# A change to a kernel

A Trainium2 kernel in Tile. Each change is traced through the code before it is run; then its result is given, and at the end why.

## The inputs

From the reference program:

~~~python
D_MODEL = 1024
BATCH = 1
SEQ = 1024
DEPTH = 1
DEC_BATCH = 8
DEC_SEQ = 8
PAST_LEN = 8192
PAGE_SIZE = 128
N_META = 16
D_RNN = D_MODEL
LRU_BLOCKS = 8
LRU_BLOCK = D_RNN // LRU_BLOCKS
CONV_W = 4
LRU_C = 8.0
HG_HEADS = 8
HG_DK = 128
HG_DV = D_MODEL // HG_HEADS
D_HG_K = HG_HEADS * HG_DK
D_HG_V = HG_HEADS * HG_DV
HG_CHUNK = 32
D_FF = 4 * D_MODEL
EPS = 1e-6
COL_WIDTHS = (D_RNN, D_RNN, D_HG_K, D_HG_K, D_HG_V, D_HG_V, D_MODEL, D_MODEL)
D_IN = D_RNN * 2 + D_HG_K * 2 + D_HG_V * 2 + D_MODEL * 2
kernel_name = 'hybrid_rglru_hgrn2_meta_decode_step'
_drawn_inputs = setup_inputs
def setup_inputs(seed: int = 0) -> dict:
    key = jax.random.key(seed)
    ks = jax.random.split(key, 24)
    nrm = jax.random.normal
    f32 = jnp.float32
    u = jax.random.uniform(ks[13], (DEPTH, D_RNN), f32, 0.9, 0.999) ** (1.0 / LRU_C)
    return {
        'x_prompt': nrm(ks[0], (BATCH, SEQ, D_MODEL), f32),
        'x_sample': nrm(ks[1], (DEC_BATCH, DEC_SEQ, D_MODEL), f32),
        'state_conv': nrm(ks[2], (DEPTH, DEC_BATCH, CONV_W - 1, D_RNN), f32),
        'state_rglru': nrm(ks[3], (DEPTH, DEC_BATCH, D_RNN), f32),
        'state_hgrn': 0.5 * nrm(ks[4], (DEPTH, DEC_BATCH, HG_HEADS, HG_DK, HG_DV), f32),
        'meta_tokens': nrm(ks[5], (N_META, D_MODEL), f32),
        'norm_gains': 1.0 + 0.05 * nrm(ks[6], (DEPTH, 4, D_MODEL), f32),
        'w_in': nrm(ks[7], (DEPTH, D_MODEL, D_IN), f32) * D_MODEL ** -0.5,
        'conv_w': nrm(ks[8], (DEPTH, CONV_W, D_RNN), f32) * CONV_W ** -0.5,
        'conv_b': 0.02 * nrm(ks[9], (DEPTH, D_RNN), f32),
        'rg_w': nrm(ks[10], (DEPTH, LRU_BLOCKS, LRU_BLOCK, LRU_BLOCK), f32) * LRU_BLOCK ** -0.5,
        'rg_b': 0.02 * nrm(ks[11], (DEPTH, D_RNN), f32),
        'ig_w': nrm(ks[12], (DEPTH, LRU_BLOCKS, LRU_BLOCK, LRU_BLOCK), f32) * LRU_BLOCK ** -0.5,
        'ig_b': 0.02 * nrm(ks[14], (DEPTH, D_RNN), f32),
        'lru_lambda': jnp.log(u) - jnp.log1p(-u),
        'hgrn_lb': 0.5 * nrm(ks[15], (DEPTH + 1, D_HG_K), f32),
        'hgrn_gnorm': 1.0 + 0.05 * nrm(ks[16], (DEPTH, D_HG_V), f32),
        'w_branch_a': nrm(ks[17], (DEPTH, D_RNN, D_MODEL), f32) * D_RNN ** -0.5,
        'w_branch_b': nrm(ks[18], (DEPTH, D_HG_V, D_MODEL), f32) * D_HG_V ** -0.5,
        'w_out': nrm(ks[19], (DEPTH, D_MODEL, D_MODEL), f32) * D_MODEL ** -0.5,
        'w_up': nrm(ks[20], (DEPTH, D_MODEL, D_FF), f32) * D_MODEL ** -0.5,
        'w_down': nrm(ks[21], (DEPTH, D_FF, D_MODEL), f32) * D_FF ** -0.5,
    }
def setup_inputs(seed=0):
    import zlib
    import numpy as np
    out = dict(_drawn_inputs(seed))
    spreads = {}
    factors = {'rg_b': 8.0, 'ig_b': 8.0}
    for name, (base, spread) in spreads.items():
        noise = np.random.default_rng([zlib.crc32(name.encode()), seed]).standard_normal(out[name].shape)
        drawn = base * np.exp(spread * noise) if base else spread * noise
        out[name] = __import__('jax').numpy.asarray(drawn.astype(out[name].dtype))
    for name, factor in factors.items():
        out[name] = (out[name] * factor).astype(out[name].dtype)
    return out
~~~

## The kernel

This version passes the check below. Parts that the changes do not touch are left out, as marked.

~~~python
import math
from contextlib import ExitStack
import concourse.bass as bass
from concourse import mybir
from concourse._compat import with_exitstack
F32 = mybir.dt.float32
F16 = mybir.dt.float16
U8 = mybir.dt.uint8
AF = mybir.ActivationFunctionType
OP = mybir.AluOpType
PSUM = bass.MemoryType.PSUM
DRAM = bass.MemoryType.DRAM
P = 128
D = 1024
KT = 8
NM = 16
NP_ = 1024
NPR = NM + NP_
NB = 8
LS = 8
T = NPR + NB * LS
TO = T - NM
UW = 3 + NPR + NB * (3 + LS)
CW = UW - 3
FF = 4096
NG = 4
EPS = 1e-6
# ... lines 28 to 34 stand in the diff
GS = math.sqrt(2.0 / math.pi)
CH1 = [(0, 384), (384, 768), (768, 1104)]
CH2 = [(0, 384), (384, 768), (768, 1088)]
CHU = [(0, 376), (376, 752), (752, 1128)]
(P_CW, P_CB, P_RB, P_IB, P_LAM, P_LB0, P_LB1, P_GN, P_G0, P_G1, P_G2, P_G3) = (
    0, 4, 5, 6, 7, 8, 9, 10, 11, 12, 13, 14)
NPAR = 15
@with_exitstack
def layer_kernel(ctx, tc, xT, w_in, w_a, w_b, w_o, w_up, w_dn, gw, par, sconv, slru, shg,
                 cident, cmask, crow, yT, o_conv, o_h, o_sp, o_ss):
    nc = tc.nc
# ... lines 46 to 53 stand in the diff
        cnt[0] += 1
        return f"{s}_{cnt[0]}"
    def bank(shape=None):
        return psh.tile([P, 512], F32, tag="h", name=nm("ph"))
    def split(src, hi, lo, scale):
        ACT.activation(hi, src, AF.Copy, scale=scale)
        DVE.scalar_tensor_tensor(lo, src, scale, hi, op0=OP.mult, op1=OP.subtract)
    slabs = []
    for h in range(8):
        slabs += [w_in[i + h] for i in (24, 16, 40, 32, 0, 8)]
    slabs += [w_in[48], w_in[56], w_in[49], w_in[57], w_a[0], w_a[1], w_b[0], w_b[1]]
# ... lines 65 to 73 stand in the diff
    wctx = ExitStack()
    wpool = [wctx.enter_context(tc.tile_pool(name="whl", bufs=4, side="right"))]
    def w_dma():
        i = state["dma"]
        if i >= len(slabs):
            return
        state["dma"] += 1
        t = wst.tile([P, KT, P], F32, tag="ws", name=nm("ws"))
        nc.sync.dma_start(t, slabs[i])
        wtiles[i] = t
    def w_hi():
        i = state["prep"]
        if i >= len(slabs):
            return
        state["prep"] += 1
        while state["dma"] < min(i + 2, len(slabs)):
            w_dma()
        src = wtiles[i]
        pool = wpool[0]
        hi = pool.tile([P, KT, P], F16, tag="wh", name=nm("wh"))
        lo = pool.tile([P, KT, P], F16, tag="wl", name=nm("wl"))
        ACT.activation(hi, src, AF.Copy, scale=SW)
        wtiles[i] = (hi, lo)
        wlo.append((lo, src, hi))
    def w_lo():
# ... lines 99 to 104 stand in the diff
    def w_get():
        i = state["get"]
        state["get"] += 1
        while state["prep"] <= i:
# ... lines 109 to 115 stand in the diff
        for i, s in enumerate(starts):
            PE.matmul(ps[:, i:i + 1], sq[:, s:s + P], ones, start=True, stop=True)
    def rs_pow(ps, n, pool, bias):
        st = pool.tile([P, n], F32, tag="st", name=nm("st"))
        DVE.tensor_scalar(st, ps[:, :n], bias, None, op0=OP.add)
        rs = pool.tile([P, n], F32, tag="rs", name=nm("rs"))
        POOL.tensor_tensor(rs, st, mhalf[:, :n], op=OP.pow)
        return rs
    def rs_stats(sq, starts, pool, bias):
        ps = bank()
        rs_mm(sq, starts, ps)
        return rs_pow(ps, len(starts), pool, bias)
    def rs_bcast(rs, items, ps):
        for i, skip, n, off in items:
            PE.matmul(ps[:, off:off + n], rs[:, i:i + 1].to_broadcast([P, P]), ident[:, skip:skip + n],
                      start=True, stop=True)
    def chunk_tiles(w):
        starts, items = [], []
        o = 0
        while o < w:
            n = min(P, w - o)
            s = o if n == P else w - P
            items.append((len(starts), P - n, n, o))
            starts.append(s)
            o += n
        return starts, items
    class BG:
        def __init__(self):
            self.q = []
            self.wait = 0.0
        def add(self, g):
            self.q.append(g)
        def advance(self):
            try:
                r = next(self.q[0])
                self.wait += 1.0 if r is None else r
            except StopIteration:
                self.q.pop(0)
        def step(self, rate=1.0):
            self.wait -= rate
            while self.q and self.wait <= 0:
                self.advance()
            if not self.q:
                self.wait = 0.0
        def drain(self, left=0):
            while len(self.q) > left:
                self.advance()
            self.wait = max(self.wait, 0.0)
# ... lines 164 to 171 left out
    def dchunk(wt, bh, bl, c0, c1, evac, tk=tick):
        wh, wl = wt
        ps = psd.tile([P, 512], F32, tag="d", name=nm("pd"))
        w = c1 - c0
        for k in range(KT):
            PE.matmul(ps[:, :w], wh[:, k, :], bh[:, k, c0:c1], start=(k == 0), stop=False)
            PE.matmul(ps[:, :w], wh[:, k, :], bl[:, k, c0:c1], start=False, stop=False)
            PE.matmul(ps[:, :w], wl[:, k, :], bh[:, k, c0:c1], start=False, stop=(k == KT - 1))
            if k == 3:
                w_lo()
                tk()
        evac(c0, c1, ps[:, :w])
        tk()
    def dense(bh, bl, chunks, evac, tk=tick, limit=10 ** 9):
        wt = w_get()
        for n, (c0, c1) in enumerate(chunks):
            if n == 1:
                prep_ahead(limit)
            dchunk(wt, bh, bl, c0, c1, evac, tk)
    p1ctx = ExitStack()
    p1 = p1ctx.enter_context(tc.tile_pool(name="p1", bufs=1))
# ... lines 193 to 200 left out
        c0, c1 = CH1[n]
# ... lines 202 to 220 left out
    def norm_rs(n):
        starts, items = chunk_tiles(CH1[n][1] - CH1[n][0])
        nst[n] = rs_stats(nst[n], starts, p1, D * EPS)
    def norm_xn(n):
        c0, c1 = CH1[n]
        w = c1 - c0
        starts, items = chunk_tiles(w)
        ps = bank()
        rs_bcast(nst[n], items, ps)
        def lo(k):
            eng = POOL if k in (1, 4, 6) else DVE
            eng.tensor_tensor(xl[:, k, c0:c1], xs[n, k // 2][:, k % 2, :], xh[:, k, c0:c1], op=OP.subtract)
        for k in range(KT):
# ... lines 234 to 236 left out
            if k:
                lo(k - 1)
        lo(KT - 1)
    pt = cst.tile([P, NPAR, 8], F32, name="par")
    nc.scalar.dma_start(pt, par)
    ident = cst.tile([P, P], F32, name="ident")
    nc.sync.dma_start(ident, cident)
    ones = cst.tile([P, 1], F32, name="ones")
    DVE.memset(ones, 1.0)
    warm = cst.tile([P, 1], F32, name="warm")
    x_load(0)
    ACT.activation(warm, ones, AF.Exp)
    w_dma()
    w_dma()
    x_load(1)
    x_load(2)
    lmf = p1.tile([P, 8, 64], F32, tag="uh", name="lmf")
    nc.sync.dma_start(lmf, cmask)
    mhalf = cst.tile([P, 9], F32, name="mhalf")
    DVE.memset(mhalf, -0.5)
    g0 = cst.tile([P, 8], F32, name="g0")
# ... lines 258 to 264 stand in the diff
    nhk = cst.tile([P, 8], F32, name="nhk")
    n4sp = cst.tile([P, 8], F32, name="n4sp")
    p2sp = cst.tile([P, 8], F32, name="p2sp")
    rbh = cst.tile([P, 8], F32, name="rbh")
    ibh = cst.tile([P, 8], F32, name="ibh")
    gnp = cst.tile([P, 8], F32, name="gnp")
# ... lines 271 to 277 stand in the diff
    DVE.tensor_tensor(t[0], l0, l1, op=OP.max)
    DVE.tensor_tensor(t[1], l0, t[0], op=OP.subtract)
    DVE.tensor_tensor(t[2], l1, t[0], op=OP.subtract)
    ACT.activation(t[3], t[1], AF.Exp)
    ACT.activation(t[4], t[2], AF.Exp)
    DVE.tensor_tensor(t[5], t[3], t[4], op=OP.add)
    DVE.reciprocal(t[5], t[5])
    DVE.tensor_tensor(t[6], t[3], t[5], op=OP.mult)
    DVE.tensor_scalar(hl, t[6], -0.5, 0.5, op0=OP.mult, op1=OP.add)
    DVE.tensor_scalar(hp, t[6], 0.5, 0.5, op0=OP.mult, op1=OP.add)
    DVE.tensor_scalar(hk, hl, SKR, None, op0=OP.mult)
    DVE.tensor_scalar(nhk, hl, -SKR, None, op0=OP.mult)
    lam = pt[:, P_LAM, :]
    ACT.activation(t[7], lam, AF.Abs)
    ACT.activation(t[8], t[7], AF.Exp, scale=-1.0)
    w_prep()
    norm_xn(0)
    norm_sq(1)
    def params2():
        DVE.tensor_scalar(t[9], t[8], 2.0, None, op0=OP.add)
        DVE.reciprocal(t[9], t[9])
        DVE.tensor_tensor(t[9], t[8], t[9], op=OP.mult)
        DVE.tensor_tensor(t[10], t[9], t[9], op=OP.mult)
        NS = 9
        DVE.memset(t[11], 1.0 / (2 * NS + 1))
        for i in range(NS - 1, -1, -1):
            DVE.tensor_tensor(t[11], t[11], t[10], op=OP.mult)
            DVE.tensor_scalar(t[11], t[11], 1.0 / (2 * i + 1), None, op0=OP.add)
        DVE.tensor_tensor(t[11], t[11], t[9], op=OP.mult)
        DVE.tensor_scalar(t[0], lam, -1.0, 0.0, op0=OP.mult, op1=OP.max)
        DVE.scalar_tensor_tensor(t[0], t[11], 2.0, t[0], op0=OP.mult, op1=OP.add)
        DVE.tensor_scalar(n4sp, t[0], -4.0, None, op0=OP.mult)
        DVE.tensor_scalar(p2sp, t[0], 2.0, None, op0=OP.mult)
        DVE.tensor_scalar(rbh, pt[:, P_RB, :], 0.5, None, op0=OP.mult)
# ... lines 312 to 326 stand in the diff
    HZh = p1.tile([P, 2, T], F16, name="HZh")
    HZl = p1.tile([P, 2, T], F16, name="HZl")
    def setup2():
        nc.scalar.dma_start(rowm, crow)
        nc.scalar.dma_start(sconv_t, sconv)
        nc.scalar.dma_start(slru_t, slru)
        POOL.tensor_copy(lm, lmf)
        POOL.memset(HZh[:, 1, :], 0.0)
        POOL.memset(HZl[:, 1, :], 0.0)
    def lru(h, up, gm):
        c1 = p1.tile([P, CW], F32, tag="uc", name=nm("uc"))
        gws = p1.tile([P, 2, P], F32, tag="gws", name=nm("gws"))
        nc.sync.dma_start(gws, gw[h])
        ACT.activation(c1, up[:, 0:CW], AF.Identity, scale=pt[:, P_CW, h:h + 1], bias=pt[:, P_CB, h:h + 1])
        yield
        for k in range(1, 4):
            DVE.scalar_tensor_tensor(c1, up[:, k:k + CW], pt[:, P_CW + k, h:h + 1], c1, op0=OP.mult, op1=OP.add)
            yield
        POOL.tensor_copy(convout[:, h, 0, :], up[:, NPR:NPR + 3])
        POOL.tensor_copy(convout[:, h, 1:, :], up[:, NPR + 3:].rearrange("p (b s) -> p b s", s=11)[:, :, 8:])
        gwh = p1.tile([P, 2, P], F16, tag="gwh", name=nm("gwh"))
# ... lines 348 to 350 left out
        ACT.activation(gwh, gws, AF.Copy, scale=SW)
        ACT.activation(uh, c1, AF.Copy, scale=SY)
        yield
        DVE.scalar_tensor_tensor(gwl, gws, SW, gwh, op0=OP.mult, op1=OP.subtract)
        DVE.scalar_tensor_tensor(ul, c1, SY, uh, op0=OP.mult, op1=OP.subtract)
        yield 2
        th = []
        for i, bb in ((0, rbh), (1, ibh)):
            tt = p1.tile([P, CW], F32, tag=f"th{i}", name=nm("th"))
# ... lines 360 to 372 left out
        DVE.scalar_tensor_tensor(c1, th[1], 1.0, c1, op0=OP.add, op1=OP.mult)
        yield
        ACT.activation(m, m, AF.Sqrt, scale=0.25)
        yield 2
        DVE.scalar_tensor_tensor(m, a, 1.0, m, op0=OP.add, op1=OP.mult)
# ... lines 378 to 380 left out
        DVE.tensor_tensor(b, m, c1, op=OP.mult)
# ... lines 382 to 385 left out
        DVE.tensor_tensor(bf, bf, tm, op=OP.add)
        DVE.memset(af, 0.0)
        yield
        hh = th[1]
        DVE.tensor_tensor_scan(hh, a, b, 0.0, op0=OP.mult, op1=OP.add)
# ... lines 391 to 398 left out
        DVE.tensor_tensor(ysv, hv, gsv, op=OP.mult)
# ... lines 400 to 408 left out
    def hgrn(h, Q, ZZ, F, V, sg):
# ... lines 410 to 432 left out
        for c0 in (0, 4, 8):
# ... lines 434 to 487 left out
        for c0 in (0, 4, 8):
# ... lines 489 to 493 left out
            ACT.activation(Kt[:rows, c0:c0 + n, :], ps[:rows, :n * P].rearrange("p (c k) -> p c k", k=P), AF.Copy,
                           scale=1.0 if c0 < 8 else 1.0 / SKR)
# ... lines 496 to 502 left out
        for c0 in (0, 4):
# ... lines 504 to 514 left out
        ps = bank()
# ... lines 516 to 534 left out
        for c0 in (0, 4, 8):
# ... lines 536 to 554 left out
        rs = rs_stats(sq, starts, p1, P * EPS * OK2 * OK2)
# ... lines 556 to 558 left out
        for c0 in (0, 4, 8):
# ... lines 560 to 574 left out
    def ev_f(h, F, ZZ):
        def f(c0, c1, ps):
            wd = c1 - c0
            t1 = pz.tile([P, 384], F32, tag="et", name=nm("et"))
            ACT.activation(t1[:, :wd], ps, AF.Tanh, scale=0.5 / KAP)
            ACT.activation(F[:, c0:c1], t1[:, :wd], AF.Identity, scale=hl[:, h:h + 1], bias=hp[:, h:h + 1])
            ACT.activation(ZZ[:, 1, c0:c1], t1[:, :wd], AF.Identity, scale=nhk[:, h:h + 1], bias=hk[:, h:h + 1])
        return f
    def ev_silu(dst):
        def f(c0, c1, ps):
            wd = c1 - c0
            t1 = pz.tile([P, 384], F32, tag="et", name=nm("et"))
            ACT.activation(t1[:, :wd], ps, AF.Tanh, scale=0.5 / KAP)
            DVE.scalar_tensor_tensor(dst[:, c0:c1], t1[:, :wd], 1.0, ps, op0=OP.add, op1=OP.mult)
        return f
    def ev_u(up, sv):
        def f(c0, c1, ps):
            if c1 <= NPR:
                ACT.activation(up[:, 3 + c0:3 + c1], ps, AF.Copy, scale=1.0 / KAP)
            else:
                ACT.activation(up[:, 3 + c0:3 + NPR], ps[:, :NPR - c0], AF.Copy, scale=1.0 / KAP)
                ACT.activation(sv[:, :, 3:11], ps[:, NPR - c0:].rearrange("p (b s) -> p b s", s=8), AF.Copy,
                               scale=1.0 / KAP)
        return f
    def ev_g(gm):
        def f(c0, c1, ps):
            wd = c1 - c0
            t1 = pz.tile([P, 384], F32, tag="et", name=nm("et"))
            ACT.activation(t1[:, :wd], ps, AF.Square, scale=1.0 / KAP)
            DVE.scalar_tensor_tensor(t1[:, :wd], t1[:, :wd], 1.0 / GC, ps, op0=OP.add, op1=OP.mult)
            ACT.activation(t1[:, :wd], t1[:, :wd], AF.Tanh, scale=GS * GC / KAP)
            DVE.scalar_tensor_tensor(gm[:, c0:c1], t1[:, :wd], 1.0, ps, op0=OP.add, op1=OP.mult)
        return f
    for h in range(8):
        bgB.drain(1)
        F = pe.tile([P, T], F32, tag="F", name=nm("F"))
        ZZ = pz.tile([P, 2, T], F32, tag="ZZ", name=nm("ZZ"))
        if h == 0:
            Q = p1.tile([P, T], F32, tag="Q", name=nm("Q"))
            sg = pe.tile([P, T], F32, tag="sg", name=nm("sg"))
            ws, evs = [], [ev_f(h, F, ZZ), ev_silu(Q), ev_silu(sg)]
            for n, (c0, c1) in enumerate(CH1):
                for i in range(3):
# ... lines 618 to 621 left out
                    if n < 2 and i == 2:
                        hk_ = [0]
                        def half():
# ... lines 625 to 637 left out
        else:
            dense(xh, xl, CH1, ev_f(h, F, ZZ))
            Q = p1.tile([P, T], F32, tag="Q", name=nm("Q"))
# ... lines 641 to 646 left out
        for c0 in (0, 4, 8):
# ... lines 648 to 659 left out
            ACT.activation(V[:rows, c0:c0 + n, :], ps[:rows, :n * P].rearrange("p (c v) -> p c v", v=P), AF.Copy,
                           scale=1.0 / KAP)
# ... lines 662 to 666 left out
        up = pe.tile([P, UW], F32, tag="up", name=nm("up"))
        POOL.memset(up[:, 0:3], 0.0)
        sv = up[:, NPR + 3:].rearrange("p (b s) -> p b s", s=11)
        POOL.tensor_copy(sv[:, :, 0:3], sconv_t[:, h, :, :])
        dense(xh, xl, CH1, ev_u(up, sv))
        bgA.drain()
        gm = pe.tile([P, T], F32, tag="gm", name=nm("gm"))
        bgA.add(lru(h, up, gm))
        dense(xh, xl, CH1, ev_g(gm))
    KM = SY * SW
    xoh, xol = xh[:, :, NM:], xl[:, :, NM:]
    def ev_m(dst):
        def f(c0, c1, ps):
            ACT.activation(dst[:, c0:c1], ps, AF.Tanh, scale=0.5 / KAP)
        return f
    tha, thb = {}, {}
    for j, d, tag in ((0, tha, "up"), (0, thb, "gm"), (1, tha, "sg"), (1, thb, "F")):
        d[j] = pe.tile([P, TO], F32, tag=tag, name=nm("tm"))
        dense(xoh, xol, CH2, ev_m(d[j]))
    bgA.drain()
    bgB.drain()
# ... lines 688 to 694 stand in the diff
    q1 = q1ctx.enter_context(tc.tile_pool(name="q1", bufs=1, reuse_waits="tile"))
    ya, yb = [], []
    for lst, src in ((ya, ya_d), (yb, yb_d)):
        for h in range(8):
            yt = q1.tile([P, 2, TO], F16, name=nm("y"))
            nc.gpsimd.dma_start(yt, src[h])
            lst.append(yt)
    class YV:
        def __init__(self, lst, i):
            self.lst, self.i = lst, i
        def __getitem__(self, key):
            _, k, c = key
            return self.lst[k][:, self.i, c]
    def ev_a(j):
        def f(c0, c1, ps):
            a = tha[j][:, c0:c1]
            DVE.scalar_tensor_tensor(a, a, 1.0, ps, op0=OP.add, op1=OP.mult)
        return f
    def ev_b(j):
        def f(c0, c1, ps):
            a, b = tha[j][:, c0:c1], thb[j][:, c0:c1]
            DVE.scalar_tensor_tensor(b, b, 1.0, ps, op0=OP.add, op1=OP.mult)
            DVE.tensor_tensor(a, a, b, op=OP.add)
            split(a, mh[:, j, c0:c1], ml[:, j, c0:c1], 0.5 * SY / KM)
        return f
    for j in (0, 1):
        dense(YV(ya, 0), YV(ya, 1), CH2, ev_a(j))
    for j in (0, 1):
        dense(YV(yb, 0), YV(yb, 1), CH2, ev_b(j))
    for j in range(2, 8):
        tha[j] = pe.tile([P, TO], F32, tag="up", name=nm("tha"))
        dense(xoh, xol, CH2, ev_m(tha[j]))
        dense(YV(ya, 0), YV(ya, 1), CH2, ev_a(j))
        thb[j] = pe.tile([P, TO], F32, tag="gm", name=nm("thb"))
        dense(xoh, xol, CH2, ev_m(thb[j]))
        dense(YV(yb, 0), YV(yb, 1), CH2, ev_b(j), limit=80)
# ... lines 731 to 867 stand in the diff
    import concourse.bacc as _bacc
    import concourse.tile as _tile
    from concourse import mybir as _mybir
    from concourse.bass_utils import run_bass_kernel_spmd as _run
    I = {k: np.asarray(v) for k, v in inputs.items()}
    def slab(w):
        k, m = w.shape
        return np.ascontiguousarray(w.reshape(k // 128, 128, m // 128, 128).transpose(2, 1, 0, 3))
    def feat(a):
# ... lines 877 to 883 stand in the diff
        I["hgrn_gnorm"], I["norm_gains"][0]], axis=0)
    par = feat(vecs.reshape(NPAR, 8, 128).transpose(2, 0, 1))
    sconv = feat(I["state_conv"][0].reshape(8, 3, 8, 128).transpose(3, 2, 0, 1))
    slru = feat(I["state_rglru"][0].reshape(8, 8, 128).transpose(2, 1, 0))
    shg = feat(I["state_hgrn"][0].transpose(1, 2, 0, 3))
    cident = np.eye(128, dtype=np.float32)
    cmask = np.zeros((128, 8, 64), np.float32)
    s = np.arange(128)[:, None]
    jj = np.arange(64)[None, :]
    for li in range(7):
        L = 2 ** li
        tt = (jj // L) * 2 * L + L + jj % L
        cmask[:, li, :] = (s // (2 * L) == tt // (2 * L)) & (s % (2 * L) < L)
    cmask[:8, 7, :8] = 1
    crow = np.zeros((128, 9), np.float32)
    crow[:16, 0] = 1.0
    for b in range(8):
# ... lines 901 to 907 stand in the diff
        "yT": (128, 8, TO), "o_conv": (128, 8, 9, 3), "o_h": (128, 8, 9), "o_sp": (8, 128, 128),
        "o_ss": (8, 128, 8, 128),
    }
    nc = _bacc.Bacc("TRN2", target_bir_lowering=False, num_devices=1)
    args = {}
    for k, a in arrays.items():
        args[k] = nc.dram_tensor("in_" + k, a.shape, _mybir.dt.from_np(a.dtype), kind="ExternalInput").ap()
    for k, shp in outs.items():
# ... lines 916 to 918 left out
    r = _run(nc, [{"in_" + k: a for k, a in arrays.items()}], core_ids=[0]).results[0]
    y = r["out_yT"].transpose(2, 1, 0).reshape(TO, 1024)
    cv = r["out_o_conv"].transpose(2, 3, 1, 0).reshape(9, 3, 1024)
    ho = r["out_o_h"].transpose(2, 1, 0).reshape(9, 1024)
    c = np.ascontiguousarray
    return (c(y[:1024].reshape(1, 1024, 1024)), c(y[1024:].reshape(8, 8, 1024)),
            c(cv[:1].reshape(1, 1, 3, 1024)), c(ho[:1].reshape(1, 1, 1024)),
            c(r["out_o_sp"].reshape(1, 1, 8, 128, 128)),
            c(cv[1:].reshape(1, 8, 3, 1024)), c(ho[1:].reshape(1, 8, 1024)),
            c(r["out_o_ss"].transpose(2, 0, 1, 3).reshape(1, 8, 8, 128, 128)))
~~~

## The check

Each version is built for the chip and then run in the instruction-level simulator with its race detector on. The run must end, and the outputs must be finite and agree with the reference within bounds. A version can fail by a data race, a semaphore race, a deadlock, NaN or inf, wrong values, a read of memory that it has not written, or a refusal by the build. The simulator fills memory that was never written with NaN and refuses most reads of bytes that still belong to an earlier tile. Tile gives a tile its slot at its first write; tiles of one tag take their slots in the order in which the code first writes them, while other ready work may be reordered; a deadlock over slots is found when the kernel is built. The race detector takes semaphore waits and drains, with what follows from them, as order. Queue order serves between TensorE's matmuls and transposes, except in the row-tile case below; on another engine it does not order a compute instruction's write after an earlier compute instruction's read, whatever the distance. It also counts as data races, when nothing orders them, two engines on one PSUM bank and 32-partition quadrant, reads included; two matmuls from different row tiles of one tiling mode into one bank and quadrant; and two Pool instructions in which different Q7 cores both read or both write the same 16 partitions, the cores being counted from each operand's start partition. A wait on an engine's compute instruction covers its earlier compute instructions. Most reads of SBUF or PSUM bytes last written under another tensor's name are refused, padding included.

## Change 1, to the kernel above

~~~diff
--- before.py
+++ after.py
@@ -28,7 +28,10 @@
 SX = 2.0 ** 8
 SW = 2.0 ** 11
 SY = 2.0 ** 6
-SA = 2.0 ** 4
+SA = 2.0 ** 2
+SX4 = 2.0 ** 6
+SW4 = 2.0 ** 10
+LCH = [(0, 272), (272, 144), (416, 128)]
 SKR = 2.0 ** 12
 KAP = SX * SW
 GC = 0.044715
@@ -46,8 +49,9 @@
     ACT, DVE, POOL, PE = nc.scalar, nc.vector, nc.gpsimd, nc.tensor
     cst = ctx.enter_context(tc.tile_pool(name="cst", bufs=1))
     wst = ctx.enter_context(tc.tile_pool(name="wst", bufs=2))
-    psd = ctx.enter_context(tc.tile_pool(name="psd", bufs=4, space=PSUM))
-    psh = ctx.enter_context(tc.tile_pool(name="psh", bufs=4, space=PSUM))
+    psum_ctx = ExitStack()
+    psd = psum_ctx.enter_context(tc.tile_pool(name="psd", bufs=4, space=PSUM))
+    psh = psum_ctx.enter_context(tc.tile_pool(name="psh", bufs=4, space=PSUM))
     dram = ctx.enter_context(tc.tile_pool(name="dram", bufs=1, space=DRAM))
     cnt = [0]
     def nm(s):
@@ -65,9 +69,6 @@
     for j in range(2, 8):
         slabs += [w_in[48 + j], w_a[j], w_in[56 + j], w_b[j]]
     slabs += [w_o[j] for j in range(8)]
-    for g in range(NG):
-        slabs += [w_up[g * 8 + j] for j in range(8)]
-        slabs += [w_dn[g, j] for j in range(8)]
     state = {"dma": 0, "prep": 0, "get": 0}
     wtiles = {}
     wlo = []
@@ -99,6 +100,17 @@
         while wlo:
             lo, src, hi = wlo.pop(0)
             DVE.scalar_tensor_tensor(lo, src, SW, hi, op0=OP.mult, op1=OP.subtract)
+    def w_load():
+        if state["dma"] <= state["prep"] + 1 and state["dma"] < len(slabs):
+            w_dma()
+    def w_get_into(dst):
+        i = state["prep"]
+        state["prep"] += 1
+        state["get"] += 1
+        while state["dma"] <= i:
+            w_dma()
+        src = wtiles.pop(i)
+        split(src, dst[0], dst[1], SW)
     def w_prep():
         w_hi()
         w_lo()
@@ -109,7 +121,8 @@
             w_prep()
         w_lo()
         return wtiles.pop(i)
-    xn_pool = ctx.enter_context(tc.tile_pool(name="xn", bufs=1))
+    xnctx = ExitStack()
+    xn_pool = xnctx.enter_context(tc.tile_pool(name="xn", bufs=1))
     xh = xn_pool.tile([P, KT, T], F16, name="xh")
     xl = xn_pool.tile([P, KT, T], F16, name="xl")
     def rs_mm(sq, starts, ps):
@@ -258,7 +271,7 @@
     DVE.tensor_scalar(g0, pt[:, P_G0, :], SX * math.sqrt(D), None, op0=OP.mult)
     norm_sq(0)
     norm_rs(0)
-    tmp8 = cst.tile([P, 12, 8], F32, name="tmp8")
+    tmp8 = p1.tile([P, 12, 8], F32, name="tmp8")
     hl = cst.tile([P, 8], F32, name="hl")
     hp = cst.tile([P, 8], F32, name="hp")
     hk = cst.tile([P, 8], F32, name="hk")
@@ -271,7 +284,7 @@
     g1 = cst.tile([P, 8], F32, name="g1")
     g2 = cst.tile([P, 8], F32, name="g2")
     g3 = cst.tile([P, 8], F32, name="g3")
-    identk = cst.tile([P, P], F32, name="identk")
+    identk = p1.tile([P, P], F32, name="identk")
     OK2 = 2.0 * KAP
     l0, l1 = pt[:, P_LB0, :], pt[:, P_LB1, :]
     t = [tmp8[:, i, :] for i in range(12)]
@@ -312,15 +325,15 @@
         DVE.tensor_scalar(ibh, pt[:, P_IB, :], 0.5, None, op0=OP.mult)
         DVE.tensor_scalar(gnp, pt[:, P_GN, :], math.sqrt(P) / OK2, None, op0=OP.mult)
         DVE.tensor_scalar(g1, pt[:, P_G1, :], math.sqrt(D), None, op0=OP.mult)
-        DVE.tensor_scalar(g2, pt[:, P_G2, :], SX * math.sqrt(D), None, op0=OP.mult)
+        DVE.tensor_scalar(g2, pt[:, P_G2, :], SX4 * math.sqrt(D), None, op0=OP.mult)
         DVE.tensor_scalar(g3, pt[:, P_G3, :], math.sqrt(D), None, op0=OP.mult)
         DVE.tensor_scalar(identk, ident, 1.0 / SKR, None, op0=OP.mult)
-    lm = cst.tile([P, 8, 64], U8, name="lm")
-    rowm = cst.tile([P, 9], F32, name="rowm")
-    sconv_t = cst.tile([P, 8, NB, 3], F32, name="sconv")
-    slru_t = cst.tile([P, 8, NB], F32, name="slru")
-    convout = cst.tile([P, 8, 9, 3], F32, name="convout")
-    hout = cst.tile([P, 8, 9], F32, name="hout")
+    lm = p1.tile([P, 8, 64], U8, name="lm")
+    rowm = p1.tile([P, 9], F32, name="rowm")
+    sconv_t = p1.tile([P, 8, NB, 3], F32, name="sconv")
+    slru_t = p1.tile([P, 8, NB], F32, name="slru")
+    convout = p1.tile([P, 8, 9, 3], F32, name="convout")
+    hout = p1.tile([P, 8, 9], F32, name="hout")
     ya_d = [dram.tile([P, 2, TO], F16, name=f"yad{h}") for h in range(8)]
     yb_d = [dram.tile([P, 2, TO], F16, name=f"ybd{h}") for h in range(8)]
     A = p1.tile([P, 9, P], F32, name="A")
@@ -688,7 +701,8 @@
     nc.sync.dma_start(o_conv, convout)
     nc.sync.dma_start(o_h, hout)
     p1ctx.close()
-    mxp = ctx.enter_context(tc.tile_pool(name="mx", bufs=1, reuse_waits="tile"))
+    mxctx = ExitStack()
+    mxp = mxctx.enter_context(tc.tile_pool(name="mx", bufs=1, reuse_waits="tile"))
     mh = mxp.tile([P, KT, TO], F16, name="mh")
     ml = mxp.tile([P, KT, TO], F16, name="ml")
     q1ctx = ExitStack()
@@ -731,137 +745,334 @@
     q1ctx.close()
     pectx.close()
     wctx.close()
-    wpool[0] = ctx.enter_context(tc.tile_pool(name="whl2", bufs=10, side="right", reuse_waits="tile"))
-    x2p = ctx.enter_context(tc.tile_pool(name="x2p", bufs=1, reuse_waits="tile"))
-    x2 = x2p.tile([P, KT, TO], F32, name="x2")
-    hh_, hl_ = xh[:, :, :TO], xl[:, :, :TO]
-    np_ctx = ExitStack()
-    n1 = np_ctx.enter_context(tc.tile_pool(name="n1", bufs=2, reuse_waits="tile"))
-    n3 = np_ctx.enter_context(tc.tile_pool(name="n3", bufs=3, reuse_waits="tile"))
-    def sumsq(acc, j, src, w):
-        if j == 0:
-            ACT.activation(acc[:, :w], src, AF.Square)
+    psum_ctx.close()
+    pq = ctx.enter_context(tc.tile_pool(name="pq", bufs=8, space=PSUM, reuse_waits="tile"))
+    ctx.enter_context(tc.manual_schedule(engines={mybir.EngineType.PE}))
+    def qbank():
+        return pq.tile([P, 512], F32, tag="q", name=nm("q"))
+    HW = TO // 2
+    CQ = HW // 2
+    ep = ctx.enter_context(tc.tile_pool(name="ep", bufs=1, side="right", reuse_waits="tile"))
+    aop = ctx.enter_context(tc.tile_pool(name="aop", bufs=11, side="right", reuse_waits="tile"))
+    asp = ctx.enter_context(tc.tile_pool(name="asp", bufs=1, side="right", reuse_waits="tile"))
+    hctx = ExitStack()
+    hop = hctx.enter_context(tc.tile_pool(name="hop", bufs=1, side="right", reuse_waits="tile"))
+    hoh = hop.tile([P, 7, 4, HW], F16, name="hoh")
+    hol = hop.tile([P, 7, 4, HW], F16, name="hol")
+    x2_d = dram.tile([P, KT, TO], F32, name="x2d")
+    sl = []
+    for g in range(NG):
+        sl += [w_up[4 * g + i] for i in range(4)]
+        sl += [w_dn[4 * g + i] for i in range(4)]
+    sstate = {"dma": 0, "prep": 0}
+    stiles = {}
+    def s_dma():
+        i = sstate["dma"]
+        if i >= len(sl):
+            return
+        sstate["dma"] += 1
+        tt = []
+        for b in range(2):
+            t = wst.tile([P, 2, 512], F32, tag="ws", name=nm("ss"))
+            nc.sync.dma_start(t, sl[i][:, 2 * b:2 * b + 2])
+            tt.append(t)
+        stiles[i] = (tt[0][:, 0], tt[1][:, 0], tt[0][:, 1], tt[1][:, 1])
+    def s_split(src, pool):
+        hi = pool.tile([P, 4, P], F16, tag="sh", name=nm("sh"))
+        lo = pool.tile([P, 4, P], F16, tag="sl", name=nm("sl"))
+        src = src.rearrange("p (k c) -> p k c", c=P)
+        ACT.activation(hi, src, AF.Copy, scale=SW4)
+        DVE.scalar_tensor_tensor(lo, src, SW4, hi, op0=OP.mult, op1=OP.subtract)
+        return hi, lo
+    def s_prep(pools):
+        i = sstate["prep"]
+        sstate["prep"] += 1
+        ops = {}
+        stiles[i, "ops"] = ops
+        def gen():
+            if sstate["dma"] <= i:
+                s_dma()
+            a11, a12, a21, a22 = stiles.pop(i)
+            sa = asp.tile([P, 512], F32, tag="sa", name=nm("sa"))
+            sb = asp.tile([P, 512], F32, tag="sb", name=nm("sb"))
+            DVE.tensor_tensor(sa, a21, a22, op=OP.add)
+            ops["S1"] = s_split(sa, pools[0])
+            yield
+            DVE.tensor_tensor(sb, a11, a21, op=OP.subtract)
+            ops["S3"] = s_split(sb, pools[1])
+            yield
+            ops["A11"] = s_split(a11, pools[2])
+            yield
+            DVE.tensor_tensor(sa, sa, a11, op=OP.subtract)
+            ops["S2"] = s_split(sa, pools[3])
+            yield
+            ops["A22"] = s_split(a22, pools[4])
+            yield
+            DVE.tensor_tensor(sa, a12, sa, op=OP.subtract)
+            ops["S4"] = s_split(sa, pools[5])
+            yield
+            ops["A12"] = s_split(a12, pools[6])
+            s_dma()
+        return gen()
+    def drain(g):
+        for _ in g:
+            pass
+    def advance(g, n):
+        for _ in range(n):
+            if next(g, 0) == 0:
+                return
+    def prod(bank_, w, ops, name, bh, bl, bi, nk, c0, first):
+        h, l = ops[name]
+        o = bank_[:, :w]
+        for k in range(nk):
+            PE.matmul(o, h[:, k, :], bh[:, bi, k, c0:c0 + w], start=first and k == 0, stop=False,
+                      skip_group_check=not first)
+            PE.matmul(o, h[:, k, :], bl[:, bi, k, c0:c0 + w], start=False, stop=False, skip_group_check=not first)
+            PE.matmul(o, l[:, k, :], bh[:, bi, k, c0:c0 + w], start=False, stop=(k == nk - 1),
+                      skip_group_check=not first)
+    def bsums(b12, b11, b21, b22, w):
+        tt = ep.tile([P, 4, CQ], F32, tag="ET", name=nm("ET"))
+        DVE.tensor_tensor(tt[:, 0, :w], b12, b11, op=OP.subtract)
+        DVE.tensor_tensor(tt[:, 1, :w], b22, tt[:, 0, :w], op=OP.subtract)
+        DVE.tensor_tensor(tt[:, 2, :w], b22, b12, op=OP.subtract)
+        DVE.tensor_tensor(tt[:, 3, :w], b21, tt[:, 1, :w], op=OP.subtract)
+        return tt[:, :, :w]
+    def bsplit(src, bh, bl):
+        ACT.activation(bh, src, AF.Copy)
+        DVE.tensor_tensor(bl, src, bh, op=OP.subtract)
+    class Steps:
+        def __init__(self):
+            self.q = []
+            self.wait = 0.0
+        def step(self, dt):
+            self.wait -= dt
+            while self.q and self.wait <= 0:
+                try:
+                    self.wait += next(self.q[0])
+                except StopIteration:
+                    self.q.pop(0)
+            if not self.q:
+                self.wait = 0.0
+        def drain(self):
+            while self.q:
+                drain(self.q.pop(0))
+            self.wait = 0.0
+    bgN = Steps()
+    ctx3 = ExitStack()
+    n1 = ctx3.enter_context(tc.tile_pool(name="n1", bufs=1, side="right", reuse_waits="tile"))
+    n3 = ctx3.enter_context(tc.tile_pool(name="n3", bufs=2, side="right", reuse_waits="tile"))
+    KO = SY * SW
+    wo = [(xh[:, j, :D].rearrange("p (k c) -> p k c", c=P), xl[:, j, :D].rearrange("p (k c) -> p k c", c=P))
+          for j in range(8)]
+    WM = 144
+    def sumsq(acc, first, src, w):
+        if first:
+            ACT.activation(acc, src, AF.Square)
         else:
-            s = n3.tile([P, 384], F32, tag="s", name=nm("s"))
+            s = n3.tile([P, WM], F32, tag="s", name=nm("s"))
             ACT.activation(s[:, :w], src, AF.Square)
-            DVE.tensor_tensor(acc[:, :w], acc[:, :w], s[:, :w], op=OP.add)
-    KO = SY * SW
-    wo = [None] * 8
-    pend = []
-    def norm1(c0, c1, acc, xr):
-        w = c1 - c0
+            DVE.tensor_tensor(acc, acc, s[:, :w], op=OP.add)
+    def stats(acc, w, bias, pool, out):
         starts, items = chunk_tiles(w)
-        rs = rs_stats(acc, starts, n1, D * EPS * KO * KO)
-        yield
-        ps = bank()
+        ps = qbank()
+        rs_mm(acc, starts, ps)
+        rs = rs_pow(ps, len(starts), pool, bias)
+        yield 1.7
+        ps = qbank()
         rs_bcast(rs, items, ps)
-        acc2 = n1.tile([P, 384], F32, tag="acc2", name=nm("acc2"))
-        for j in range(KT):
-            xx = x2[:, j, c0:c1]
-            DVE.scalar_tensor_tensor(xx, xx, g1[:, j:j + 1], ps[:, :w], op0=OP.mult, op1=OP.mult)
-            DVE.tensor_tensor(xx, xx, xr[:, j, :w], op=OP.add)
-            sumsq(acc2, j, xx, w)
-            if j % 2:
-                yield
-        rs = rs_stats(acc2, starts, n1, D * EPS)
-        yield
-        ps = bank()
-        rs_bcast(rs, items, ps)
-        for j in range(KT):
-            ot = n3.tile([P, 384], F32, tag="ot", name=nm("ot"))
-            o = ot[:, :w]
-            DVE.scalar_tensor_tensor(o, x2[:, j, c0:c1], g2[:, j:j + 1], ps[:, :w], op0=OP.mult, op1=OP.mult)
-            ACT.activation(hh_[:, j, c0:c1], o, AF.Copy)
-            DVE.tensor_tensor(hl_[:, j, c0:c1], o, hh_[:, j, c0:c1], op=OP.subtract)
-            if j % 2:
-                yield
-    bgN = BG()
-    def tkN():
-        bgN.step()
-    for n, (c0, c1) in enumerate(CH2):
-        w = c1 - c0
-        xr = n1.tile([P, KT, 384], F32, tag="xr", name=nm("xr"), bufs=2)
-        nc.gpsimd.dma_start(xr[:, :, :w], xT[:, :, NM + c0:NM + c1])
-        acc = n1.tile([P, 384], F32, tag="acc", name=nm("acc"))
-        for j in range(KT):
-            if n == 0:
-                wo[j] = w_get()
-                if j < 7:
-                    w_prep()
-            def ev_o(c0, c1, ps):
-                ACT.activation(x2[:, j, c0:c1], ps, AF.Copy)
-                sumsq(acc, j, ps, c1 - c0)
-            dchunk(wo[j], mh, ml, c0, c1, ev_o, tkN)
-        bgN.drain(1)
-        bgN.add(norm1(c0, c1, acc, xr))
-    KU = SX * SW
-    KD = SA * SW
-    NF = 5
-    ah, al = mh, ml
-    def ev_up(j):
-        def f(c0, c1, ps):
-            w = c1 - c0
-            r = n3.tile([P, 384], F32, tag="r", name=nm("r"))
-            ACT.activation(r[:, :w], ps, AF.Relu, scale=1.0 / KU)
-            DVE.tensor_tensor(r[:, :w], r[:, :w], r[:, :w], op=OP.mult)
-            split(r[:, :w], ah[:, j, c0:c1], al[:, j, c0:c1], SA)
-        return f
-    def ev_dn(g, j):
-        def f(c0, c1, ps):
+        out.append(ps[:, :w])
+    s_dma()
+    WIN = [(0, 144), (144, 128), (272, 144), (416, 128)]
+    x2c = {}
+    def norm2(c0, w, half, xx, acc):
+        r = w / CQ + 0.1
+        t0 = half * HW + c0
+        yield 1.5
+        out = []
+        yield from stats(acc[:, :w], w, D * EPS * KO * KO, n3, out)
+        acc2 = n1.tile([P, WM], F32, tag="acc2", name=nm("acc2"))
+        for j in range(0, KT, 2):
+            xr = n3.tile([P, 2, WM], F32, tag="xr", name=nm("xr"))
+            nc.scalar.dma_start(xr[:, :, :w], xT[:, j:j + 2, NM + t0:NM + t0 + w])
+            for i in (j, j + 1):
+                DVE.scalar_tensor_tensor(xx[:, i, :w], xx[:, i, :w], g1[:, i:i + 1], out[0], op0=OP.mult, op1=OP.mult)
+                POOL.tensor_tensor(xx[:, i, :w], xx[:, i, :w], xr[:, i - j, :w], op=OP.add)
+                sumsq(acc2[:, :w], i == 0, xx[:, i, :w], w)
+            yield 1.6 * r
+        nc.sync.dma_start(x2_d[:, :, t0:t0 + w], xx[:, :, :w])
+        yield 2.0
+        yield from stats(acc2[:, :w], w, D * EPS, n3, out)
+        rs = out[1]
+        if half == 0:
+            for k in range(KT):
+                DVE.scalar_tensor_tensor(xx[:, k, :w], xx[:, k, :w], g2[:, k:k + 1], rs, op0=OP.mult, op1=OP.mult)
+            x2c[c0] = xx
+            return
+        hn = x2c[c0]
+        for k in range(4):
+            e = ep.tile([P, 4, CQ], F32, tag=f"EB{k % 2}", name=nm("EB"))
+            for s, kk in ((0, k), (3, k + 4)):
+                DVE.scalar_tensor_tensor(e[:, s, :w], xx[:, kk, :w], g2[:, kk:kk + 1], rs, op0=OP.mult, op1=OP.mult)
+            b11, b21, b12, b22 = hn[:, k, :w], hn[:, k + 4, :w], e[:, 0, :w], e[:, 3, :w]
+            hh, hl_ = hoh[:, :, k, c0:c0 + w], hol[:, :, k, c0:c0 + w]
+            tt = bsums(b12, b11, b21, b22, w)
+            bsplit(tt[:, 0:2], hh[:, 3:5], hl_[:, 3:5])
+            bsplit(tt[:, 2:4], hh[:, 5:7], hl_[:, 5:7])
+            bsplit(hn[:, k:8:4, :w], hh[:, 0:2], hl_[:, 0:2])
+            bsplit(b22, hh[:, 2], hl_[:, 2])
+            yield 3.5 * r
+    gens0 = s_prep([aop] * 7)
+    for n, (c0, w) in enumerate(WIN):
+        for half in range(2):
+            t0 = half * HW + c0
+            xx = n3.tile([P, KT, WM], F32, tag=f"x2{half}", name=nm("x2c"))
+            acc = n3.tile([P, WM], F32, tag="acc", name=nm("acc"))
+            for j in range(KT):
+                if n == 0 and half == 0:
+                    w_get_into(wo[j])
+                    if j < 7:
+                        w_load()
+                ps = qbank()
+                for k in range(KT):
+                    PE.matmul(ps[:, :w], wo[j][0][:, k, :], mh[:, k, t0:t0 + w], start=(k == 0), stop=False)
+                    PE.matmul(ps[:, :w], wo[j][0][:, k, :], ml[:, k, t0:t0 + w], start=False, stop=False)
+                    PE.matmul(ps[:, :w], wo[j][1][:, k, :], mh[:, k, t0:t0 + w], start=False, stop=(k == KT - 1))
+                ACT.activation(xx[:, j, :w], ps[:, :w], AF.Copy)
+                sumsq(acc[:, :w], j == 0, ps[:, :w], w)
+                bgN.step(24 * (w / 2400 + 0.0025))
+            bgN.q.append(norm2(c0, w, half, xx, acc))
+            if n == 1 and half == 1:
+                drain(gens0)
+    KU = SX4 * SW4
+    KD = SA * SW4
+    mlp = {}
+    def pairc(ops, bh, bl, c0, w, fin, hook=None):
+        b4, b3, b1, b2 = qbank(), qbank(), qbank(), qbank()
+        U = mlp["up"].tile([P, 2, CQ], F32, tag="U", name=nm("U"))
+        u, v = U[:, 0, :w], U[:, 1, :w]
+        def p(b, name, bi, first):
+            prod(b, w, ops, name, bh, bl, bi, 4, c0, first)
+            if hook:
+                hook(12 * (w / 2400 + 0.0025))
+        p(b4, "S1", 3, True)
+        ACT.activation(v, b4[:, :w], AF.Copy)
+        p(b3, "S3", 5, True)
+        DVE.tensor_tensor(v, v, b3[:, :w], op=OP.add)
+        p(b1, "A11", 0, True)
+        ACT.activation(u, b1[:, :w], AF.Copy)
+        p(b2, "S2", 4, True)
+        DVE.tensor_tensor(u, u, b2[:, :w], op=OP.add)
+        p(b3, "A22", 6, False)
+        p(b4, "S4", 2, False)
+        p(b1, "A12", 1, False)
+        fin(b1[:, :w], b3[:, :w], b4[:, :w], u, v, c0, w)
+    eb = [0]
+    def up_fin(i):
+        def fin(b1, b3, b4, u, v, c0, w):
+            eb[0] ^= 1
+            e = ep.tile([P, 4, CQ], F32, tag=f"EB{eb[0]}", name=nm("EB"))[:, :, :w]
+            sc = math.sqrt(SA) / KU
+            DVE.tensor_tensor(e[:, 3], u, v, op=OP.add)
+            DVE.tensor_tensor(e[:, 2], u, b3, op=OP.add)
+            ACT.activation(e[:, 2:4], e[:, 2:4], AF.Relu, scale=sc)
+            DVE.tensor_tensor(e[:, 0], u, b4, op=OP.add)
+            ACT.activation(e[:, 1], b1, AF.Relu, scale=sc)
+            ACT.activation(e[:, 0], e[:, 0], AF.Relu, scale=sc)
+            ACT.activation(e, e, AF.Square)
+            hh, hl_ = aoh[:, :, i, c0:c0 + w], aol[:, :, i, c0:c0 + w]
+            tt = bsums(e[:, 0], e[:, 1], e[:, 2], e[:, 3], w)
+            bsplit(e[:, 1:4], hh[:, 0:3], hl_[:, 0:3])
+            bsplit(tt, hh[:, 3:7], hl_[:, 3:7])
+        return fin
+    def dn_fin(g, o):
+        def fin(b1, b3, b4, u, v, c0, w):
+            f11, f21, f12, f22 = (mlp["facc"][:, o, q, c0:c0 + w] for q in range(4))
             if g == 0:
-                ACT.activation(acc[:, j, c0:c1], ps, AF.Copy)
+                DVE.tensor_tensor(f22, u, v, op=OP.add)
+                DVE.tensor_tensor(f21, u, b3, op=OP.add)
+                DVE.tensor_tensor(f12, u, b4, op=OP.add)
+                ACT.activation(f11, b1, AF.Copy)
             else:
-                DVE.tensor_tensor(acc[:, j, c0:c1], acc[:, j, c0:c1], ps, op=OP.add)
-        return f
-    ws = []
-    for j in range(NF):
-        ws.append(w_get())
-        w_prep()
-        for c0, c1 in CH2[:2]:
-            dchunk(ws[j], hh_, hl_, c0, c1, ev_up(j), tkN)
-    bgN.drain()
-    for j in range(NF):
-        dchunk(ws[j], hh_, hl_, *CH2[2], ev_up(j), tkN)
-    np_ctx.close()
+                DVE.tensor_tensor(f22, f22, u, op=OP.add)
+                DVE.tensor_tensor(f21, f21, u, op=OP.add)
+                DVE.tensor_tensor(f12, f12, u, op=OP.add)
+                DVE.tensor_tensor(f22, f22, v, op=OP.add)
+                DVE.tensor_tensor(f21, f21, b3, op=OP.add)
+                DVE.tensor_tensor(f12, f12, b4, op=OP.add)
+                DVE.tensor_tensor(f11, f11, b1, op=OP.add)
+        return fin
+    mxctx.close()
+    xnctx.close()
     mp = ctx.enter_context(tc.tile_pool(name="mp", bufs=1, reuse_waits="tile"))
-    acc = mp.tile([P, KT, TO], F32, name="facc")
-    m2 = ctx.enter_context(tc.tile_pool(name="m2", bufs=2, reuse_waits="tile"))
-    n3 = ctx.enter_context(tc.tile_pool(name="n3b", bufs=3, reuse_waits="tile"))
-    for g in range(NG):
-        for j in range(NF if g == 0 else 0, KT):
-            dense(hh_, hl_, CH2, ev_up(j), tkN)
-        if g < NG - 1:
-            for j in range(KT):
-                dense(ah, al, CH2, ev_dn(g, j), tkN)
-    def norm2(c0, c1, sacc):
-        w = c1 - c0
-        starts, items = chunk_tiles(w)
-        rs = rs_stats(sacc, starts, m2, D * EPS * KD * KD)
-        yield
-        ps = bank()
-        rs_bcast(rs, items, ps)
-        for j in range(KT):
-            f = acc[:, j, c0:c1]
-            DVE.scalar_tensor_tensor(f, f, g3[:, j:j + 1], ps[:, :w], op0=OP.mult, op1=OP.mult)
-            xx = x2[:, j, c0:c1]
-            DVE.tensor_tensor(xx, xx, f, op=OP.add)
-            nc.sync.dma_start(yT[:, j, c0:c1], xx)
-            if j % 2:
-                yield
-    wd = [None] * 8
-    for n, (c0, c1) in enumerate(CH2):
-        sacc = m2.tile([P, 384], F32, tag="sacc", name=nm("sacc"))
-        for j in range(KT):
-            if n == 0:
-                wd[j] = w_get()
-                w_prep()
-            def ev_l(c0, c1, ps):
-                f = acc[:, j, c0:c1]
-                DVE.tensor_tensor(f, f, ps, op=OP.add)
-                sumsq(sacc, j, f, c1 - c0)
-            dchunk(wd[j], ah, al, c0, c1, ev_l, tkN)
-        bgN.drain(1)
-        bgN.add(norm2(c0, c1, sacc))
+    aoh = mp.tile([P, 7, 4, HW], F16, name="aoh")
+    aol = mp.tile([P, 7, 4, HW], F16, name="aol")
+    mlp["up"] = ctx.enter_context(tc.tile_pool(name="mu", bufs=2, reuse_waits="tile"))
+    t1ctx = ExitStack()
+    t1p = t1ctx.enter_context(tc.tile_pool(name="t1p", bufs=3, reuse_waits="tile"))
+    drain(s_prep([aop] * 4 + [t1p] * 3))
+    ops01 = [stiles.pop((q, "ops")) for q in range(2)]
+    for n, (c0, w) in enumerate(LCH):
+        if n:
+            bgN.drain()
+        for q in range(2):
+            pairc(ops01[q], hoh, hol, c0, w, up_fin(q), bgN.step)
+    t1ctx.close()
+    ctx3.close()
+    fp = ctx.enter_context(tc.tile_pool(name="fp", bufs=1, reuse_waits="tile"))
+    facc = fp.tile([P, 4, 4, HW], F32, name="facc")
+    mlp["facc"] = facc
+    npair = 8 * NG - 3
+    drain(s_prep([aop] * 7))
+    for q in range(2, npair - 1):
+        g, i = divmod(q, 8)
+        ops = stiles.pop((q, "ops"))
+        nxt = s_prep([aop] * 7)
+        for c in range(2):
+            if i < 4:
+                pairc(ops, hoh, hol, c * CQ, CQ, up_fin(i))
+            else:
+                pairc(ops, aoh, aol, c * CQ, CQ, dn_fin(g, i - 4))
+            if c == 0:
+                advance(nxt, 4)
+            else:
+                drain(nxt)
+    hctx.close()
+    l1 = ctx.enter_context(tc.tile_pool(name="l1", bufs=21, side="right", reuse_waits="tile"))
+    l2 = ctx.enter_context(tc.tile_pool(name="l2", bufs=2, side="right", reuse_waits="tile"))
+    lops = [stiles.pop((npair - 1, "ops"))]
+    for o in range(1, 4):
+        drain(s_prep([l1] * 7))
+        lops.append(stiles.pop((npair - 1 + o, "ops")))
+    def norm_out(c0, w, sacc):
+        for half in range(2):
+            out = []
+            yield from stats(sacc[:, half, :w], w, D * EPS * KD * KD, l2, out)
+            for o in range(4):
+                xr = l2.tile([P, 2, CQ], F32, tag="xr", name=nm("xr"))
+                t0 = half * HW + c0
+                nc.scalar.dma_start(xr[:, :, :w], x2_d[:, o:8:4, t0:t0 + w])
+                for r in range(2):
+                    j = o + 4 * r
+                    f = facc[:, o, 2 * half + r, c0:c0 + w]
+                    DVE.scalar_tensor_tensor(f, f, g3[:, j:j + 1], out[0], op0=OP.mult, op1=OP.mult)
+                    DVE.tensor_tensor(f, f, xr[:, r, :w], op=OP.add)
+                nc.sync.dma_start(yT[:, o:8:4, t0:t0 + w], facc[:, o, 2 * half:2 * half + 2, c0:c0 + w])
+                yield 1.5
+    for c0, w in LCH:
+        sacc = l2.tile([P, 2, CQ], F32, tag="sacc", name=nm("sacc"))
+        for o in range(4):
+            pairc(lops[o], aoh, aol, c0, w, dn_fin(NG - 1, o), bgN.step)
+            for r in range(2):
+                src = facc[:, o, r:4:2, c0:c0 + w]
+                if o == 0 and r == 0:
+                    ACT.activation(sacc[:, :, :w], src, AF.Square)
+                else:
+                    s = l2.tile([P, 2, CQ], F32, tag="s", name=nm("s"))
+                    ACT.activation(s[:, :, :w], src, AF.Square)
+                    DVE.tensor_tensor(sacc[:, :, :w], sacc[:, :, :w], s[:, :, :w], op=OP.add)
+        bgN.drain()
+        bgN.q.append(norm_out(c0, w, sacc))
+        bgN.wait = 3.0
     bgN.drain()
 def kernel(**inputs):
     import numpy as np
@@ -877,7 +1088,10 @@
         return np.ascontiguousarray(a)
     x = np.concatenate([I["meta_tokens"], I["x_prompt"][0], I["x_sample"].reshape(64, 1024)], axis=0)
     xT = feat(x.T.reshape(8, 128, T).transpose(1, 0, 2))
-    wd = I["w_down"][0].reshape(NG, 8, 128, 8, 128).transpose(0, 3, 2, 1, 4)
+    wu = I["w_up"][0].reshape(2, 4, 128, NG, 2, 4, 128).transpose(3, 5, 2, 4, 0, 1, 6)
+    wu = wu.reshape(NG * 4, 128, 4, 512)[:, :, [0, 2, 1, 3]]
+    wd = I["w_down"][0].reshape(NG, 2, 4, 128, 2, 4, 128).transpose(0, 5, 3, 4, 1, 2, 6)
+    wd = wd.reshape(NG * 4, 128, 4, 512)[:, :, [0, 2, 1, 3]]
     gwp = np.stack([I["rg_w"][0], I["ig_w"][0]], axis=2)
     vecs = np.concatenate([
         I["conv_w"][0], I["conv_b"], I["rg_b"], I["ig_b"], I["lru_lambda"], I["hgrn_lb"],
@@ -901,7 +1115,7 @@
         crow[16 + 8 * b:24 + 8 * b, 1 + b] = 1.0
     arrays = {
         "xT": xT, "w_in": slab(I["w_in"][0]), "w_a": slab(I["w_branch_a"][0]), "w_b": slab(I["w_branch_b"][0]),
-        "w_o": slab(I["w_out"][0]), "w_up": slab(I["w_up"][0]), "w_dn": feat(wd), "gw": feat(gwp), "par": par,
+        "w_o": slab(I["w_out"][0]), "w_up": feat(wu), "w_dn": feat(wd), "gw": feat(gwp), "par": par,
         "sconv": sconv, "slru": slru, "shg": shg, "cident": cident, "cmask": cmask, "crow": crow,
     }
     outs = {
~~~

### Trace

1. Hunks in order.
- Constants: SA 16→4, new SX4=64, SW4=1024, LCH.
- psd/psh move into `psum_ctx`. The FF slabs leave `slabs`, which keeps 48+8+24+8=88 entries. `w_load` and `w_get_into` are new, and xn gets `xnctx`.
- tmp8, identk, lm, rowm, sconv_t, slru_t, convout and hout go cst→p1. g2 uses SX4. mx gets `mxctx`.
- The tail is new: one PSUM pool pq (8 banks, tag "q"), PE in manual order, pools ep/aop/asp/hop/n1/n3/mp/mu/t1p/fp/l1/l2, DRAM tile x2_d, and a seven-product block multiply.
- Host: w_up and w_dn become (16,128,4,512).

2. Moved tiles. convout and hout are stored by `nc.sync.dma_start(o_conv, convout)` and the next line before `p1ctx.close()`. The printed uses of t, identk and sconv_t lie in setup and the head loop, and bgA and bgB are drained before the close. The pools go down as mx then xn, last opened first. Closed for the printed lines.

3. Is the seven-product algebra right? b4=S1·B[3], with T1=b12−b11. b3=S3·B[5], with T3=b22−b12. v=P5+P7. b1=A11·b11 and u=P1, then u+=S2·T2 with T2=b22−T1. After that b3+=A22·(b21−T2), b4+=S4·b22 and b1+=A12·b21. With S2=A21+A22−A11, S3=A11−A21 and S4=A12−S2, C11=b1, C21=u+b3, C12=u+b4 and C22=u+v. That is Winograd's form. `hh[:, 0:2]` is b11,b21, slot 2 is b22, and slots 3..6 are T1..T4, matching the `bi` values 0,1,2,3,4,5,6.

4. Host layout. wu transposes to (g, i, p, outhalf, inhalf, k, c). Four blocks A11,A12,A21,A22 reordered [0,2,1,3] give A11,A21,A12,A22. `stiles[i] = (tt[0][:, 0], tt[1][:, 0], tt[0][:, 1], tt[1][:, 1])` restores a11,a12,a21,a22. wd does the same with o. For facc, q=2·half+r, and norm_out uses `2 * half + r` with j=o+4r. Agreement.

5. PSUM accumulation. The first product sets start at k=0. The second, for example `p(b3, "A22", 6, False)`, has start False throughout. The Trainium skill's PSUM page says a matmul without the first flag adds where the bit is set. No other start touches that bank in between, since the tile is still live. The ACT or DVE read between the groups is a tracked dependency. Values add correctly.

6. Ranges. The normed input is scaled by 64, so peaks are about 400 and T sums below 2000. Weights are about 0.03·1024, with sums of a few hundred. The activation is SA·relu², near 150 at its peak. All lie below fp16's 65504. The lo parts' absolute error has a floor near 3e-8. `sc = sqrt(SA)/KU` and KD=SA·SW4 agree with `D * EPS * KD * KD`.

7. Space, bytes per partition. Printed cst is 480+512+32+32+64+13·32=1536, and wst is 8192. Right side: ep 3·4352=13056, aop 11·2048=22528, asp 4096, hop 60928, n1 576, n3 2·11584=23168, total 124352.
- WIN phase left: 9728+35328+34816=79872, sum 204224.
- LCH phase left: 9728+60928+4352+6144=81152, sum 205504.
- Middle phase: left 9728+60928+4352+34816=109824, right 13056+22528+4096+60928=100608, sum 210432.
- Last phase: right 39680+43008+13184=95872, sum 205696.
Against about 208 KiB, the middle phase leaves about 2,400. An unprinted cst tile could matter, but none is visible. It fits.

8. wst tag "ws", two slots. After slab 79 is prepared, `while state["dma"] < min(i + 2, ...)` has loaded slab 80. `s_dma()` before WIN then writes two ws tiles X and Y, and `w_load` writes slab 81 after them. X and Y are read only in gens0, drained at n=1, half=1. Does wo[1] wait for ever? gens0 holds only DVE and ACT work on X, Y, asp and 7 of 11 aop slots, none of it behind PE. Its closing `s_dma()` comes later in tag order and is not needed. Only PE is in manual order, so the ready gens0 work can run early, free X and Y, and let slab 81 in. There is no cycle, though this rests on reordering.

9. n3 tags against the manual PE order. One half supplies 12.0 units at w=144 and 10.7 at w=128. norm2 costs about 10.9/10.5 for half 0 and 19.7/18.5 for half 1. With zero at the end of the first half, service ends are near 10.9, 31.7, 42.3, 60.8, 71.8 and 91.5.
- x20 at n=2 is first written at 33.4, and its old reader finished emitting before 31.7.
- x20 at n=3 is first written at 57.4. The last block of the old reader comes near 58.8, but it holds no PE instruction.
- acc (2 slots) for n=3 half 0 is first written at 57.4. It needs the `rs_mm` of norm2(n=2, half 0), emitted near 62.3, about four groups later in PE order. Meanwhile j=0's bank waits, two s tiles fill, and j=3's bank waits. Two held banks of eight let PE reach that rs_mm. acc for n=3 half 1 has the same gap (68.2 against 73.3); the norm2 steps in that gap take no s tile.
No cycle of slots forms.

10. aop in steady state. Seven are held and `advance(nxt, 4)` fills eleven. The three others take slots of S1, S3 and A11 of the pair just emitted by `pairc` c=1. q=0 takes 7, and q=1 takes 4 plus 3 of t1p. The loop ends at q=27 with nxt=28. l1 then receives 3·7=21 of 21. The s_dma at each generator's end follows its last read.

11. Coverage. LCH chunk 0 reads hoh columns 0..271, from windows 0 and 1, whose norm2 was emitted by about 60.8, before WIN ends at 78.9. Chunks 1 and 2 follow `bgN.drain()`. Every slot 0..6 and k 0..3 is written. For w=144, chunk_tiles gives starts 0 and 16 and 16 tail columns from skip 112, correct.

12. Operands. Each DVE instruction has at most one PSUM tensor input. `POOL.tensor_tensor` on xx and xr is SBUF only and starts at partition 0. PSUM widths are at most 272 fp32. norm2 and norm_out yield numbers, as Steps needs. gens0 and nxt yield None but go only through `drain` and `advance`, where None is not 0.

13. Weighing. No printed line gives a wrong value, an uncovered read or a certain cycle. The riskiest new accesses are the early ws tiles of `s_dma()` ahead of slab 81, closed by gens0 holding only unpinned DVE/ACT work, and acc reuse against manual PE order, closed by `bufs=8` in pq. The residual risks are a builder refusal over the margin of about 2,400 bytes and a slot deadlock. The forecast is a pass.

Verdict before the run: it passes the check (chance of passing: 73 in 100).

### Result

The version passed the check.

## Why change 1 passed

A near version deadlocked:

~~~text
DeadlockException: Deadlock detected!
Tile ss_1436_14174 (needed by I-14175, InstDMACopy from kernel.py::777) is waiting for a slot of tag 'ws' of pool 'wst' (bufs=2); all of that tag's slots are held by ss_1286_12925, ss_1435_14172.
Tile x2c_1287_12927 (needed by I-12954, InstActivation from kernel.py::939) is waiting for a slot of tag 'x20' of pool 'n1' (bufs=1); all of that tag's slots are held by x2c_1208_12315.
Tile xr_1374_13763 (needed by I-13764, InstDMACopy from kernel.py::895) is waiting for a slot of tag 'xr' of pool 'n3' (bufs=2); all of that tag's slots are held by xr_1365_13683, xr_1369_13722.
[cut]
~~~

From that version to this one (the hunks that bear on the fault; 3 others are left out):

~~~diff
--- before.py
+++ after.py
@@ -882,15 +883,15 @@
         out.append(ps[:, :w])
     s_dma()
-    WIN = [(0, 272), (272, 144), (416, 128)]
+    WIN = [(0, 144), (144, 128), (272, 144), (416, 128)]
     x2c = {}
     def norm2(c0, w, half, xx, acc):
-        r = w / CQ
+        r = w / CQ + 0.1
         t0 = half * HW + c0
         yield 1.5
         out = []
         yield from stats(acc[:, :w], w, D * EPS * KO * KO, n3, out)
-        acc2 = n1.tile([P, CQ], F32, tag="acc2", name=nm("acc2"))
+        acc2 = n1.tile([P, WM], F32, tag="acc2", name=nm("acc2"))
         for j in range(0, KT, 2):
-            xr = n3.tile([P, 2, CQ], F32, tag="xr", name=nm("xr"))
+            xr = n3.tile([P, 2, WM], F32, tag="xr", name=nm("xr"))
             nc.scalar.dma_start(xr[:, :, :w], xT[:, j:j + 2, NM + t0:NM + t0 + w])
             for i in (j, j + 1):
@@ -925,6 +926,6 @@
         for half in range(2):
             t0 = half * HW + c0
-            xx = n1.tile([P, KT, CQ], F32, tag=f"x2{half}", name=nm("x2c"))
-            acc = n3.tile([P, CQ], F32, tag="acc", name=nm("acc"))
+            xx = n3.tile([P, KT, WM], F32, tag=f"x2{half}", name=nm("x2c"))
+            acc = n3.tile([P, WM], F32, tag="acc", name=nm("acc"))
             for j in range(KT):
                 if n == 0 and half == 0:
~~~

The riskiest place is the reuse of the x2 tiles while PE order is pinned. A half-0 tile stays live until `norm2` of half 1 has read it through `hn = x2c[c0]`, and that `norm2` has PE work of its own (`rs_mm`, `rs_bcast`).

In the near version `n1.tile` gave tag x20 one slot. By name order, x2c_1287 is the half-0 tile of window 1 (ss_1286, from the drained gens0, comes just before it), and x2c_1208 is that of window 0. Its last reader had only just been queued. At width 144 the new half costs 12.0 units, and eight copies wait for the slot, each holding a bank. The second statistics of that `norm2` come 11.6 units in, behind those matmuls and short of a bank. The message names the slot wait; the bank half of the cycle is likely. The xr and ws waits are likely knock-on.

Now `xx = n3.tile(...)` has two slots, so window 1 takes the second. The first reuse is at window 2, at 33.4 units, after the old reader ended by 31.7. At window 3 (57.4) the last old block, near 58.8, has no PE instruction. The narrower `WIN` makes room for the second slot. The rule comes from the code and the message.

On a chip. No chip run of this version is shown, and a pass in the simulator leaves that open.

The trace in hindsight. Step 9 decided it: it tested slot reuse of x20 and acc against the pinned PE order. Recounted, 12.0 and 10.7 units per half, 10.9/10.5 and 19.7/18.5 per `norm2`, and 31.7, 60.8, 71.8 and 91.5 all hold. So do step 7's 210432 bytes of about 208 KiB and step 10's 21 slots of l1.

Steps 2 and 7 leaned on left-out lines. Step 8 relied on gens0 being free to run early. The pass settles three doubts for the build and simulator: the margin of about 2,400 bytes, slab 81 behind the early ws tiles, and the acc gaps. Step 13 ranks the ws tiles and acc as riskiest and omits the x2 slot count, which step 9 had covered.

To carry over. When a change pins PE order and interleaves a background generator, check for each tile tag that the old tile's last reader needs no PE instruction placed behind matmuls whose evacuation waits for that same slot, counting the free PSUM banks.
